# A change to a kernel

A Trainium2 kernel in raw Bass. Each change is traced through the code before it is run; then its result is given, and at the end why.

## The inputs

From the reference program:

~~~python
D_MODEL = 1024
BATCH = 1
SEQ = 1024
DEPTH = 1
DEC_BATCH = 8
DEC_SEQ = 8
PAST_LEN = 2048
PAGE_SIZE = 128
D_ATTN = D_MODEL // 2
D_CONV = D_MODEL - D_ATTN
HEAD_DIM = 64
N_HEADS = D_ATTN // HEAD_DIM
N_KV_HEADS = 2
KV_DIM = N_KV_HEADS * HEAD_DIM
WINDOW = 128
BLOCK = 128
CONV_WIDTH = 31
CONV_GROUPS = 8
MEM_LEN = 256
MEM_HEADS = 4
MEM_HEAD_DIM = D_MODEL // MEM_HEADS
N_GROUPS = 4
EXPERTS_PER_GROUP = 8
N_EXPERTS = N_GROUPS * EXPERTS_PER_GROUP
TOP_K = 2
D_EXPERT = D_MODEL // 4
D_IN = D_ATTN + 2 * KV_DIM + 2 * D_CONV
EPS = 1e-6
NEG_INF = -1e30
kernel_name = 'hymba_swa_conformer_hmoe_step'
~~~

The reference program's inputs, by name, type and shape:

~~~text
x_prompt: float32 [1, 1024, 1024]
x_sample: float32 [8, 8, 1024]
cache_swa_k: float32 [1, 8, 128, 2, 64]
cache_swa_v: float32 [1, 8, 128, 2, 64]
state_conv: float32 [1, 8, 30, 512]
cache_mem_k: float32 [1, 8, 256, 4, 256]
cache_mem_v: float32 [1, 8, 256, 4, 256]
mem_prompt: float32 [1, 256, 1024]
norm_mix_g: float32 [1, 1024]
w_in: float32 [1, 1024, 1792]
q_norm_g: float32 [1, 64]
k_norm_g: float32 [1, 64]
attn_sinks: float32 [1, 8]
conv_dw_w: float32 [1, 31, 512]
conv_dw_b: float32 [1, 512]
conv_ln_g: float32 [1, 512]
conv_ln_b: float32 [1, 512]
w_out: float32 [1, 1024, 1024]
norm_xa_g: float32 [1, 1024]
norm_mem_g: float32 [1, 1024]
w_mq: float32 [1, 1024, 1024]
w_mk: float32 [1, 1024, 1024]
w_mv: float32 [1, 1024, 1024]
mq_norm_g: float32 [1, 256]
mk_norm_g: float32 [1, 256]
w_mo: float32 [1, 1024, 1024]
norm_ffn_g: float32 [1, 1024]
w_router_group: float32 [1, 1024, 4]
b_router_group: float32 [1, 4]
w_router_expert: float32 [1, 1024, 32]
b_router_expert: float32 [1, 32]
w_exp_gate: float32 [1, 32, 1024, 256]
w_exp_up: float32 [1, 32, 1024, 256]
w_exp_down: float32 [1, 32, 256, 1024]
~~~

## The kernel

This version passes the check below. Parts that the changes do not touch are left out, as marked.

~~~python
import numpy as np
import concourse.bass as bass
from concourse import mybir
from contextlib import ExitStack
D = 1024
DC = D // 128
SEQ, DEC_B, DEC_T = 1024, 8, 8
NS = DEC_B * DEC_T
NTOK = SEQ + NS
HEADS, HD, KVH = 8, 64, 2
CONV, TAPS = 512, 31
CC = CONV // 128
PAST = TAPS - 1
DIN = 512 + 2 * 128 + 2 * CONV
MEM, MH, MHD = 256, 4, 256
NG, EPG = 4, 8
NE, FE = 32, 256
NT = 9
OVER = 16
NSLOT = NE + OVER
NB = NE + 1
# ... lines 22 to 27 stand in the diff
CONSTS = [("ident", 128), ("mean", 128), ("dist", 256), ("dist_s", 772), ("tri", 128), ("ones", 128),
          ("iota", 128), ("tri33", 33), ("tok", NT), ("thr", 8), ("o16", OVER)]
CAT = {}
_at = 0
for _n, _w in CONSTS:
    CAT[_n] = (_at, _at + _w)
    _at += _w
NCONST = _at
def shape_constants():
# ... lines 37 to 58 left out
    put("iota", np.tile(p[None, :], (128, 1)))
    put("tri33", (np.arange(32)[:, None] < np.arange(33)[None, :]) * 1.0)
    tok = np.zeros((128, NT))
# ... lines 62 to 65 left out
    put("thr", np.tile(128.0 * np.arange(1, 9)[None, :], (128, 1)))
    put("o16", np.tile(np.arange(OVER)[None, :], (128, 1)))
    return c
def rows_of(s):
    return NS if s == 0 else 128
def build(nc, i, o):
# ... lines 72 to 75 left out
    X = mybir.AxisListType.X
    ctx = ExitStack()
    with ctx:
# ... lines 79 to 82 left out
        W = sb("W", 38912)
        RIN, ROUT, RMQ, RMO = 0, 14336, 22528, 30720
        G = sb("G", 12800)
# ... lines 86 to 94 left out
        LG = sb("LG", NT * 36)
        WR = sb("WR", DC * 36)
        gates = sb("gates", 2 * NT)
        idxs = sb("idxs", 4, i32)
        rows_i = sb("rows_i", PASSES * 2 * NT, i32)
        idx_i = sb("idx_i", NSLOT, i32)
        eid_i = sb("eid_i", OVER + 1, i32)
        mhalf = sb("mhalf", 1)
        st = sb("st", 96)
        def view(base, off, *dims):
            n = int(np.prod(dims))
            v = base[:, off:off + n]
            if len(dims) == 2:
                return v.rearrange("p (a b) -> p a b", a=dims[0])
            if len(dims) == 3:
                return v.rearrange("p (a b c) -> p a b c", a=dims[0], b=dims[1])
            if len(dims) == 4:
                return v.rearrange("p (a b c d) -> p a b c d", a=dims[0], b=dims[1], c=dims[2])
            return v
# ... lines 114 to 121 left out
        XR = [view(G, 4096 + 1024 * r, D) for r in range(4)]
# ... lines 123 to 162 left out
        SQ2 = view(W, ROUT + 5120, D)
        MKB = [view(W, RIN + 2048 * r, 2, D) for r in range(2)]
        MVB = [view(W, RIN + 4096 + 2048 * r, 2, D) for r in range(2)] + MKB
        MKTB = [view(W, RIN + 8192 + 2048 * r, DC, MEM) for r in range(2)]
        QP2 = view(W, RIN + 12288, DEC_B, DC, 32)
# ... lines 168 to 196 stand in the diff
        WD = [view(W, a + 4096, 2, D) for a in SLOT]
        ZG = [view(W, ROUT + 1024 * r, D) for r in range(2)]
        HG = [view(W, ROUT + 2048 + 1024 * r, DC, 128) for r in range(2)]
        YB = [view(W, ROUT + 4096 + 1024 * r, D) for r in range(2)]
        EB = [view(W, ROUT + 6144 + 256 * r, FE) for r in range(2)]
        AB = [view(W, ROUT + 6656 + 256 * r, FE) for r in range(2)]
        AT = [view(W, ROUT + 7168 + 256 * r, 2, 128) for r in range(2)]
        XS = [view(G, a, D) for a in (0, 1024, 2048, 3072, 8192)] + [XR[s % 4] for s in range(5, NT)]
        CY = [view(W, a + 1024 * r, D) for a in (12288, 28672, 36864) for r in range(2)]
        B = [ctx.enter_context(nc.psum_tensor(f"bank{k}", [128, 512], f32)) for k in range(8)]
        x1_d = nc.dram_tensor("x1_scratch", [NTOK, D], f32).ap()
        x2_d = nc.dram_tensor("x2_scratch", [NTOK, D], f32).ap()
# ... lines 209 to 212 left out
        def tok_rows(t, s):
            return t[SEQ:NTOK, :] if s == 0 else t[(s - 1) * 128:s * 128, :]
# ... lines 215 to 220 left out
        M = {n: sem(n) for n in """c_in small_in wmk_in wmv_in win_in wout_in wmq_in wmo_in dist_in wr_in skv_in rconst_in
            moved_out vec_tdone vec_ready mhalf_ready mean_eps
            x_sq x_rs z_ready zt_done ht_ready
            mk_done mv_done mk_sq mk_ssq mk_rs mk_normed mkn_ready mv_ready mkt_done mktA_ready mktD_ready mem_out
            pq_done pub_done qn_ready kn_ready v_ready kvu_out
            ub_sig u_ready qT_done uT_done kT_done qT_ready uT_ready kT_ready
            skt_done skt_ready qp2_zero qp2_ready sst_done sst_ready
            sc_done s_ready nm_ready s_exp p_ready ptA_done ptD_done ptA_ready ptD_ready pvA_done pvD_done otA_ready ot2D_ready
# ... lines 229 to 237 stand in the diff
            "q2_ssq": ("qk_ssq", 2 + 2 * NT),
# ... lines 239 to 261 left out
            "mkbA_ready": ("skt_ready", 2),
# ... lines 263 to 273 stand in the diff
            "over_e": ("gu_exp", NB),
            "over_at": ("at_done", NB),
            "over_atr": ("at_ready", NB),
# ... lines 277 to 282 stand in the diff
        for name, first in ALIAS.items():
# ... lines 284 to 293 left out
        def bc(ap, n, axis):
            if axis == 2:
                return ap[:, :, None].to_broadcast([ap.shape[0], ap.shape[1], n])
            return ap[:, None, :].to_broadcast([ap.shape[0], n, ap.shape[1]])
# ... lines 298 to 308 left out
        def spread_pt(mt, b):
            dst = PTP[:, 2 * mt:2 * mt + 2, b, :].rearrange("p g (h q) -> p g h q", h=MH)[:, :, :, DEC_T * b:DEC_T * b + DEC_T]
# ... lines 311 to 321 left out
        def _(sp):
            kc = i["consts"]
# ... lines 324 to 367 left out
            for it in range(NT + 2):
# ... lines 369 to 405 left out
                if s3 == 6 or s3 == 7:
                    s = s3 - 6
                    sp.wait_ge(x1_out[s], 32)
                    sp.dma_start(XR[s][0:rows_of(s), :], tok_rows(x1_d, s)).then_inc(x1_in[s], 16)
# ... lines 410 to 415 left out
                sp.dma_start(MKB[b % 2], i["cache_mem_k"][0, b].rearrange("(h p) e d -> p h (e d)", p=128)).then_inc(mk_in[b % 2], 16)
# ... lines 417 to 422 stand in the diff
                    if s3 <= 4:
                        sp.wait_ge(x2_out[s3 % 4], 16 * (s3 // 4 + 1))
                    sp.dma_start(tok_rows(z3_d, s3), Z3[0:rows_of(s3), :]).then_inc(M["z3_out"], 16)
                if 2 <= it + 2 < NT:
                    k = (it + 2) % 4
                    if it + 2 == 3:
                        sp.wait_ge(x1_out[3], 32)
                    sp.dma_start(XR[k], tok_rows(x1_d, it + 2)).then_inc(x1_in[k], 16)
# ... lines 431 to 438 left out
                if 0 <= s2 < NT:
                    sp.wait_ge(M["x2_ready"], AFTER["x2_ready"] + 2 * s2 + 2)
                    if s2 <= 4:
                        sp.dma_start(tok_rows(x2_d, s2), XR[s2 % 4][0:rows_of(s2), :]).then_inc(x2_out[s2 % 4], 16)
# ... lines 443 to 446 left out
                if s1 == NT - 1:
                    sp.wait_ge(M["mq_done"], AFTER["mq_done"] + 2 * NT)
# ... lines 449 to 466 stand in the diff
                elif n + 4 == NE:
                    first = sp.value_load(eid_i[0:1, 0:1], min_val=0, max_val=NE - 1)
                    load_expert(sp, first, 0, wexp_in[0])
            total = sp.value_load(eid_i[0:1, OVER:OVER + 1], min_val=0, max_val=OVER)
# ... lines 471 to 477 left out
            for s in range(NT):
                sp.wait_ge(M["cy_used"], 2 * NT * (PASSES - 1) + 2 * s + 2)
                dst = o["y_s"].rearrange("b t d -> (b t) d") if s == 0 else o["y_p"][0, (s - 1) * 128:s * 128, :]
# ... lines 481 to 486 left out
        def _(pool):
# ... lines 488 to 546 left out
            pool.wait_ge(M["route_ready"], 1)
            pool.wait_ge(M["z3_out"], 16 * NT)
            for n in range(2):
                gather(idx_i[:, n:n + 1], zg_in[n], ZG[n])
            for n in range(NB - 2):
                pool.wait_ge(M["zt4_done"], 2 * n + 2)
                gather(idx_i[:, n + 2:n + 3], zg_in[n % 2], ZG[n % 2])
# ... lines 554 to 560 stand in the diff
            for n in range(NB - 2, NE):
                for q in comb_at(n):
                    gather_y(q)
            pool.wait_ge(zg_in[0], 16 * (NE // 2 + 1))
            pool.wait_ge(M["zt4_done"], 2 * NB)
            total = pool.value_load(eid_i[0:1, OVER:OVER + 1], min_val=0, max_val=OVER)
            with pool.Fori(1, OVER) as n:
                with pool.If(total > n):
                    pool.tensor_copy(idxs[:, 0:1], idx_i[:, bass.ds(n + NE, 1)]).then_inc(M["idx_copied"], 1)
                    pool.wait_ge(M["idx_copied"], n)
                    pool.sem_inc(M["gather_go"], 1)
# ... lines 572 to 578 left out
        def _(pe):
# ... lines 580 to 786 left out
            def turn_memory(b):
                pe.wait_ge(mk_in[b % 2], 16 * (b // 2 + 1))
                for mt in range(2):
                    for half, (got, done) in enumerate((("mkbA_ready", "mkb_tA"), ("mkbD_ready", "mkb_tD"))):
                        if b:
                            pe.wait_ge(M[got], AFTER[got] + 2 * b + mt - 1)
                        bank = B[(4 if mt == 0 else 0) + half]
                        for c in range(4):
# ... lines 795 to 803 stand in the diff
                        pe.wait_ge(M["pt2A_ready"], AFTER["pt2A_ready"] + s1 - 1)
# ... lines 805 to 853 left out
                if 0 <= s2 < NT:
# ... lines 855 to 857 left out
                    for mt in range(2):
# ... lines 859 to 861 left out
                        else:
# ... lines 863 to 868 stand in the diff
# ... lines 869 to 882 left out
                    else:
                        for c in range(DC):
                            for mt in range(2):
# ... lines 886 to 892 stand in the diff
                        for c in range(4):
# ... lines 894 to 899 stand in the diff
# ... lines 900 to 902 left out
                if 0 <= s2 < NT:
                    if s2 == 0:
                        pe.wait_ge(M["wmo_in"], 64)
# ... lines 906 to 928 stand in the diff
# ... lines 929 to 941 left out
            def expert_step(n):
                p = n % 2
                if n + 1 < NB:
                    pe.wait_ge(M["hg_ready"], n * 2 + 4)
                    pe.wait_ge(wexp_in[(n + 1) % 4], ((n + 1) // 4 + 1) * 48)
                    if n:
                        pe.wait_ge(M["ab_ready"], n)
                    gate_up((n + 1) % 4, 1 - p).then_inc(M["gu_done"], 1)
                if n + 2 < NB:
# ... lines 951 to 960 stand in the diff
                for mm in down(n % 4, p):
                    mm.then_inc(M["dn_done"], 1)
            pe.wait_ge(M["route_ready"], 1)
            for mm in turn_rows(0, 0, zg_in[0], 16):
                mm.then_inc(M["zt4_done"], 1)
            pe.wait_ge(M["hg_ready"], 2)
            pe.wait_ge(wexp_in[0], 48)
            gate_up(0, 0).then_inc(M["gu_done"], 1)
# ... lines 969 to 992 left out
        def _(act):
# ... lines 994 to 1018 left out
            for it in range(NT + 2):
# ... lines 1020 to 1094 left out
                if s1 < NT:
                    nxt = s1 + 1
# ... lines 1097 to 1115 left out
            for it in range(NT + 2):
# ... lines 1117 to 1128 left out
                if 0 <= s2 < NT:
# ... lines 1130 to 1143 left out
                    if s2 == 0:
                        act.wait_ge(M["ptp_zero"], 1)
                        for b in range(4):
                            dst, src = spread_pt(0, b)
# ... lines 1148 to 1150 left out
                        dst, src = gather_ot(0)
# ... lines 1152 to 1157 left out
                if s1 < NT:
                    n1 = rows_of(s1)
                    act.wait_ge(M["zt_done"], 2 * (s1 + NT + 3))
                    for half in range(2):
                        act.wait_ge(M["mq_done"], AFTER["mq_done"] + 2 * s1 + half + 1)
                        act.activation(Z[0:n1, 512 * half:512 * half + 512], B[4 + half][0:n1, :], ACT.Square).then_inc(M["q2_sq"], 1)
                if s1 + 1 < NT:
                    nxt = s1 + 1
                    act.wait_ge(x1_in[nxt % 4], 16 * (nxt // 4 + 1))
# ... lines 1167 to 1178 stand in the diff
                act.activation(EB[p], B[2 + p][:, 0:FE], ACT.Silu).then_inc(M["gu_exp"], 1)
                act.wait_ge(M["at_done"], n + 1)
                act.activation(AT[p], B[4 + p][:, 0:256].rearrange("p (c t) -> p c t", c=2), ACT.Copy).then_inc(M["at_ready"], 1)
                if n >= 2:
                    act.wait_ge(y_out[p], (n // 2) * 16)
                act.wait_ge(M["dn_done"], n * 2 + 1)
                act.activation(YB[p][:, 0:512], B[6][:, :], ACT.Copy).then_inc(M["yb_readyA"], 1)
# ... lines 1186 to 1198 left out
        def _(dve):
            steps = [0]
            def link(ins):
                steps[0] += 1
                ins.then_inc(M["dve"], 1)
                dve.wait_ge(M["dve"], steps[0])
# ... lines 1205 to 1244 left out
                dve.tensor_tensor(MK_N, MK_N, bc(GMK, MH, 1), ALU.mult).then_inc(M["mkn_ready"], 1)
                dve.wait_ge(M["mkt_done"], 2 * m + 2)
                dve.tensor_copy(MKT[:, 4:8, m * 128:(m + 1) * 128], B[7][:, :].rearrange("p (c t) -> p c t", c=4)).then_inc(M["mktD_ready"], 1)
# ... lines 1248 to 1265 left out
            for it in range(NT + 2):
# ... lines 1267 to 1395 left out
                if 0 <= s3:
                    xr = XR[(s3 + 2) % 4]
                    for half in range(2):
                        dve.wait_ge(M["wo_done"], 2 * s3 + half + 1)
                        cols = slice(512 * half, 512 * half + 512)
                        dve.tensor_tensor(xr[0:n3, cols], B[half][0:n3, :], xr[0:n3, cols], ALU.add).then_inc(M["x1_ready"], 1)
                if 0 <= s2 < NT:
                    conv_taps(s2, CUTS[6], CC * TAPS)
                    if s2 + 1 < NT:
                        dve.wait_ge(M["conv_tap"], CC * TAPS * (s2 + 1))
                        if s2 == 0:
# ... lines 1407 to 1415 stand in the diff
                    take_hT(s1 + NT + 2, n1, V_XA)
                if 0 <= s2 < NT:
# ... lines 1418 to 1425 left out
                    if s2 == 0:
# ... lines 1427 to 1431 left out
                        for b in range(DEC_B):
                            for mt in range(2):
                                dve.wait_ge(M["mkb_tD"], AFTER["mkb_tD"] + 2 * b + mt + 1)
# ... lines 1435 to 1441 stand in the diff
                        dve.wait_ge(M["z3_out"], 16 * s3)
                        dve.wait_ge(M["z3t_done"], 2 * s3)
                    dve.tensor_scalar(Z3[0:n3, :], XR[s3 % 4][0:n3, :], st[0:n3, 41:42], None, ALU.mult).then_inc(M["z3_ready"], 1)
                if 0 <= s2 < NT:
                    if s2 == 0:
# ... lines 1447 to 1454 left out
                        for b in range(4):
                            dst, src = spread_pt(1, b)
# ... lines 1457 to 1461 left out
                        dst, src = gather_ot(1)
                        dve.tensor_copy(dst, src).then_inc(M["ot2D_ready"], 1)
                    else:
# ... lines 1465 to 1469 left out
                        dve.wait_ge(M["dve"], steps[0])
                        dve.tensor_scalar(st[0:n2, 50:54], st[0:n2, 42:46], -MSCALE, None, ALU.mult).then_inc(M["nm2_ready"], 1)
                        dve.wait_ge(M["s2_exp"], AFTER["s2_exp"] + 4 * s2 + 4)
                        link(dve.reciprocal(st[0:n2, 82:86], st[0:n2, 58:62]))
                        dve.tensor_tensor(S2[0:n2, :, :], S2[0:n2, :, :], bc(st[0:n2, 82:86], MEM, 2), ALU.mult).then_inc(M["p2_ready"], 1)
                        dve.wait_ge(M["pt2D_done"], AFTER["pt2D_done"] + s2 + 1)
# ... lines 1476 to 1491 stand in the diff
                    dve.tensor_tensor(LG[0:n3, 36 * s3:36 * s3 + 36], B[2][0:n3, 0:36], br_bc[0:n3, :], ALU.add).then_inc(M["lg_ready"], 1)
                if s1 < NT:
# ... lines 1494 to 1496 left out
                    dve.tensor_reduce(st[0:n1, 32:36], Z[0:n1, :].rearrange("p (h d) -> p h d", h=MH), X, ALU.add).then_inc(M["q2_ssq"], 1)
                    dve.wait_ge(M["q2_ssq"], AFTER["q2_ssq"] + s1 + 1)
                    if s1 + 1 < NT:
                        norm_z(s1 + NT + 3, rows_of(s1 + 1), XR[(s1 + 1) % 4])
                    dve.wait_ge(M["q2_rs"], AFTER["q2_rs"] + s1 + 1)
                    if s1:
                        dve.wait_ge(M["q2T_done"], AFTER["q2T_done"] + 2 * s1)
# ... lines 1504 to 1605 stand in the diff
                    dve.tensor_tensor(buf[:, 4 * half:4 * half + 4, :], B[half][:, :].rearrange("p (c t) -> p c t", c=4), gain(V_FFN + 4 * half, 4), ALU.mult).then_inc(ready, 1)
            def activate(p, e, a):
                return dve.tensor_tensor(a, B[2 + p][:, FE:2 * FE], e, ALU.mult)
            def combine(q):
# ... lines 1610 to 1613 left out
                if q:
                    dve.wait_ge(M["cy_used"], q)
                dve.scalar_tensor_tensor(XS[s][0:n, :], CY[q % CRING][0:n, :], gm[0:n, at:at + 1], XS[s][0:n, :],
                                         ALU.mult, ALU.add).then_inc(M["cy_used"], 1)
            def expert_step(n):
                p = n % 2
                dve.wait_ge(M["gu_exp"], n + 1)
                if n >= 2:
                    dve.wait_ge(M["at_done"], n - 1)
# ... lines 1623 to 1629 stand in the diff
                    take_rows(None, HG[p], M["zt4_done"], n * 2 + 5, M["hg_ready"])
                if n >= 2:
# ... lines 1632 to 1637 stand in the diff
                expert_step(n)
            total = dve.value_load(eid_i[0:1, OVER:OVER + 1], min_val=0, max_val=OVER)
            with dve.Fori(1, OVER) as n:
                with dve.If(total > n):
                    take_rows(None, HG[0], M["over_t"], n * 2 + (2 * NB - 1), M["over_h"])
                    dve.wait_ge(M["over_e"], AFTER["over_e"] + n)
                    activate(0, EB[0], AB[0]).then_inc(M["ab_ready"], 1)
                    dve.wait_ge(y_out[0], n * 16 + 8 * NE)
# ... lines 1646 to 1657 left out
def kernel(**inputs):
# ... lines 1659 to 1668 left out
    i["consts"] = nc.dram_tensor("in_consts", (128, NCONST), f32, kind="ExternalInput").ap()
# ... lines 1670 to 1674 left out
~~~

## The check

Each version is built for the chip and then run in the instruction-level simulator with its race detector on. The run must end, and the outputs must be finite and agree with the reference within bounds. A version can fail by a data race, a semaphore race, a deadlock, NaN or inf, wrong values, a read of memory that it has not written, or a refusal by the build. The simulator fills memory that was never written with NaN and refuses most reads of bytes that still belong to an earlier tile.

## Change 1, to the kernel above

~~~diff
--- before.py
+++ after.py
@@ -22,6 +22,7 @@
 PASSES, PER_PASS = 4, 8
 CRING = 6
 PAD_TOK, PAD_ROW = 4096.0, 60000.0
+OVER_AT = 5
 EPS = 1e-6
 MASKED = 1e30
 SCALE, MSCALE = HD ** -0.5, MHD ** -0.5
@@ -168,29 +169,33 @@
         S2S = view(W, ROUT, 2, MEM)
         OS = view(W, ROUT + 512, 2, MHD)
         PTP = view(W, ROUT + 3072, 4, 4, 128)
-        SQ3 = view(W, ROUT + 6144, D)
-        RC = G[:, 0:NCONST - CAT["tri"][0]]
+        RC = W[:, ROUT + 7680:ROUT + 7680 + NCONST - CAT["tri"][0]]
         def rc(name):
             lo = CAT[name][0] - CAT["tri"][0]
             return RC[:, lo:lo + CAT[name][1] - CAT[name][0]]
         tri, ones, iota, tri33, tok, thr, o16 = (rc(n) for n in ("tri", "ones", "iota", "tri33", "tok", "thr", "o16"))
-        _r = [512]
+        LG3 = view(LG, 0, NT, 36)
+        _t = [ROUT + 6144]
+        def tt(*dims):
+            v = view(W, _t[0], *dims)
+            _t[0] += int(np.prod(dims))
+            return v
+        down8, T_TOP, T_KEY, T_OG, T_SEL, T_O = tt(8), tt(4), tt(EPG), tt(NG), tt(EPG), tt(2, EPG)
+        RO, RP3, RM, RR, RQ, IDXA = tt(2, NE), tt(2, NE), tt(NE), tt(2, 128), tt(2, NE), tt(NE)
+        assert _t[0] <= ROUT + 7680 and NCONST - CAT["tri"][0] <= 450
+        RA = view(W, ROUT + 8130, NE)
+        _r = [0]
         def rt(*dims):
             v = view(G, _r[0], *dims)
             _r[0] += int(np.prod(dims))
             return v
-        down8, R_M1, R_M2, RT9, R_T9, R_PG, R_E2 = rt(8), rt(NT), rt(NT), rt(NT), rt(NT), rt(NT), rt(NT)
-        R_OG, R_K4, R_EG = rt(NT, NG), rt(NT, NG), rt(NT, NG)
-        R_SEL, R_T8, R_K8, R_O1, R_O2 = (rt(NT, EPG) for _ in range(5))
-        RO, RP3 = rt(2 * NT, NE), rt(2 * NT, NE)
-        RM3, RA3 = rt(NT, NE), rt(NT, NE)
-        RM, RA = RM3.rearrange("p t e -> p (t e)"), RA3.rearrange("p t e -> p (t e)")
-        RTOT, R_CNT, R_GT, ROV, RBASE = rt(NE), rt(1), rt(8), rt(128), rt(33)
+        R_T9, R_PG, R_E2, R_EG = rt(NT), rt(NT), rt(NT), rt(NT, NG)
+        R_CNT, R_GT, ROV, RBASE = rt(1), rt(8), rt(128), rt(33)
         R_RANK, R_EXP, R_BASE, R_FL, R_ROW = (rt(2 * NT) for _ in range(5))
-        RG8, RE3, R_EID = rt(2 * NT, 8), rt(OVER, NE), rt(OVER)
+        RE2, RG8, RE3, R_EID = rt(2 * NT, NE), rt(2 * NT, 8), rt(OVER, NE), rt(OVER)
         R_GE, R_PM = rt(PASSES + 1, 2 * NT), rt(PASSES, 2 * NT)
         assert _r[0] <= 4096
-        RR, RQ = view(G, 9216, 2 * NT, 128), view(G, 11520, 2 * NT, NSLOT)
+        RRO, RQO = view(G, 9216, 2 * NT, 128), view(G, 11520, 2 * NT, OVER)
         gm = dwT[:, 0:PASSES * 2 * NT]
         SLOT = [0, 6144, RMQ, RMO]
         WGU = [view(W, a, DC, 2 * FE) for a in SLOT]
@@ -229,9 +234,9 @@
             conv_tap halo ln1_done xc_ready ln_sq ln_diag ln3_done ln2_done lnr_ready ln_rs v_act ln_sig ct_ready wo_done x1_ready
             mkb_used mvb_used ptp_zero os_ready oT_done
             z3_sq z3_rs z3_ready z3_out z3t_done h3_ready rt_done lg_ready
-            r_arg r_exp ex_chain r_pref route_ready
-            idx_copied gather_go zt4_done hg_ready gu_done gu_exp ab_ready at_done at_ready dn_done yb_readyA yb_readyD
-            comb_ready cy_used xs_in y_done dve""".split()}
+            r_tot r_cnt r_ov r_base r_arg route_ready over_ready
+            idx_copied zt4_done hg_ready gu_done gu_exp ab_ready at_done at_ready dn_done yb_readyA yb_readyD
+            cy_used xs_in y_done dve""".split()}
         AFTER, ALIAS = {}, {}
         for name, (first, count) in {
             "q2_sq": ("qk_sq", 4 + 2 * NT),
@@ -263,11 +268,6 @@
             "mkb_tA": ("skt_done", 2),
             "mkb_tD": ("sst_done", 2),
             "mkbD_ready": ("halo", NT - 1),
-            "r_mask": ("r_arg", 2),
-            "r_ov": ("r_arg", 3),
-            "r_rows": ("r_arg", 4),
-            "r_base": ("r_pref", 1),
-            "r_table": ("r_pref", 2),
             "over_t": ("zt4_done", 2 * NB),
             "over_h": ("hg_ready", 2 * NB),
             "over_gu": ("gu_done", NB),
@@ -277,6 +277,13 @@
             "over_dn": ("dn_done", 2 * NB),
             "over_yA": ("yb_readyA", NB),
             "over_yD": ("yb_readyD", NB),
+            "gather_go": ("mhalf_ready", 1),
+            "r_hot": ("mk_normed", 4),
+            "r_rank": ("mkt_done", 4),
+            "r_rows": ("mkn_ready", 2),
+            "r_acc": ("mktD_ready", 2),
+            "r_table": ("vec_tdone", 1),
+            "r_exp": ("sst_ready", 2),
         }.items():
             AFTER[name] = count
             ALIAS[name] = first
@@ -417,6 +424,7 @@
             for it in range(NT + 2):
                 s1, s2, s3 = it, it - 1, it - 2
                 if it == 0:
+                    sp.dma_start(RC, kc[:, CAT["tri"][0]:NCONST]).then_inc(M["rconst_in"], 16)
                     sp.wait_ge(x1_out[2], 48)
                 if s3 >= 0:
                     sp.wait_ge(M["z3_ready"], s3 + 1)
@@ -449,18 +457,16 @@
                     load_expert(sp, 2, 2, wexp_in[2])
             sp.wait_ge(M["mo_done"], AFTER["mo_done"] + 2 * NT)
             load_expert(sp, 3, 3, wexp_in[3])
-            r0 = CAT["tri"][0]
-            sp.wait_ge(M["x2_ready"], AFTER["x2_ready"] + 2 * NT)
-            sp.dma_start(RC, kc[:, r0:NCONST]).then_inc(M["rconst_in"], 16)
             def store_y(n):
                 sp.wait_ge(M["yb_readyA"], n + 1)
                 sp.wait_ge(M["yb_readyD"], n + 1)
                 g = min(n // PER_PASS, PASSES - 1)
                 sp.dma_start(y_d[g][(n - PER_PASS * g) * 128:(n - PER_PASS * g + 1) * 128, :], YB[n % 2]).then_inc(y_out[n % 2], 16)
-            sp.wait_ge(M["comb_ready"], 1)
-            for s in range(5):
-                sp.dma_start(XS[s][0:rows_of(s), :], tok_rows(x2_d, s)).then_inc(M["xs_in"], 16)
             for n in range(NB):
+                if n == OVER_AT + 2:
+                    sp.wait_ge(M["over_ready"], 1)
+                    for s in range(5):
+                        sp.dma_start(XS[s][0:rows_of(s), :], tok_rows(x2_d, s)).then_inc(M["xs_in"], 16)
                 store_y(n)
                 if n + 4 < NE:
                     load_expert(sp, n + 4, n % 4, wexp_in[n % 4])
@@ -554,7 +560,7 @@
                 for q in comb_at(n):
                     if q % (2 * NT) == 0:
                         g = q // (2 * NT)
-                        pool.wait_ge(M["comb_ready"], 1)
+                        pool.wait_ge(M["over_ready"], 1)
                         for p in range(2):
                             pool.wait_ge(y_out[p], 16 * (PER_PASS // 2) * (g + 1))
                     gather_y(q)
@@ -795,9 +801,22 @@
                             k = 4 * half + c
                             mm = pe.transpose(bank[:, c * 128:(c + 1) * 128], MKB[b % 2][:, mt, k * 128:(k + 1) * 128], ident)
                         mm.then_inc(M[done], 1)
+            def route_rank(s4):
+                n4 = rows_of(s4)
+                pe.wait_ge(M["r_hot"], AFTER["r_hot"] + s4 + 1)
+                mm = pe.matmul(B[3][0:n4, 0:NE], tri[0:n4, 0:n4], RM[0:n4, :], start=True, stop=(s4 == 0))
+                if s4:
+                    mm = pe.matmul(B[3][:, 0:NE], ones, RA, start=False, stop=True)
+                mm.then_inc(M["r_rank"], 1)
+            def route_table(s4):
+                n4 = rows_of(s4)
+                pe.wait_ge(M["r_rows"], AFTER["r_rows"] + s4 + 1)
+                for k in range(2):
+                    mm = pe.matmul(B[3][:, 64:64 + NE], RR[0:n4, k, :], RQ[0:n4, k, :], start=(k == 0), stop=(k == 1))
+                mm.then_inc(M["r_table"], 1)
             pe.wait_ge(M["x1_ready"], 2 * NT)
-            for it in range(NT + 2):
-                s1, s2, s3 = it, it - 1, it - 2
+            for it in range(NT + 3):
+                s1, s2, s3, s4 = it, it - 1, it - 2, it - 3
                 if s1 < NT:
                     n1 = rows_of(s1)
                     if s1 >= 2:
@@ -863,6 +882,8 @@
                             for h in range(MH):
                                 mm = pe.transpose(B[mt][:, h * 128:h * 128 + n2], S2[0:n2, h, mt * 128:(mt + 1) * 128], ident[0:n2, 0:n2])
                         mm.then_inc(M["pt2A_done" if mt == 0 else "pt2D_done"], 1)
+                    if s4 >= 0:
+                        route_rank(s4)
                     pe.wait_ge(M["pt2A_ready"], AFTER["pt2A_ready"] + s2 + 1)
                     pe.wait_ge(M["pt2D_ready"], AFTER["pt2D_ready"] + s2 + 1)
                     if s2 == 0:
@@ -886,7 +907,12 @@
                                 mm = pe.matmul(B[6 + c // 4][:, (c % 4) * 128:(c % 4) * 128 + 128], MV[:, mt, c * 128:(c + 1) * 128], PT2[:, mt, c // 2, :], start=(mt == 0), stop=(mt == 1))
                             if c % 4 == 3:
                                 mm.then_inc(M["pv2A_done" if c == 3 else "pv2D_done"], 1)
-                if 0 <= s3:
+                if s2 >= NT:
+                    pe.wait_ge(M["x2_ready"], AFTER["x2_ready"] + 2 * NT)
+                    route_rank(s4)
+                if s4 >= 0 and s3 != NT - 1:
+                    route_table(s4)
+                if 0 <= s3 < NT:
                     n3 = rows_of(s3)
                     pe.wait_ge(M["z3_ready"], s3 + 1)
                     for half in range(2):
@@ -894,6 +920,8 @@
                             k = 4 * half + c
                             mm = pe.transpose(B[half][:, c * 128:c * 128 + n3], Z3[0:n3, k * 128:(k + 1) * 128], ident[0:n3, 0:n3])
                         mm.then_inc(M["z3t_done"], 1)
+                    if s3 == NT - 1:
+                        route_table(s4)
                     pe.wait_ge(M["h3_ready"], 2 * s3 + 2)
                     pe.wait_ge(M["wr_in"], 32)
                     wr = view(WR, 0, DC, 36)
@@ -906,23 +934,17 @@
                     pe.wait_ge(M["ot2A_ready"], AFTER["ot2A_ready"] + s2 + 1)
                     pe.wait_ge(M["ot2D_ready"], s2 + 1)
                     for half in (1, 0):
+                        if half == 1 and s4 >= 0:
+                            pe.wait_ge(M["r_acc"], AFTER["r_acc"] + s4 + 1)
                         if half == 0 and s3 >= 0:
                             pe.wait_ge(M["lg_ready"], s3 + 1)
                         for c in range(DC):
                             mm = pe.matmul(B[2 + half][0:n2, :], OT2[:, c, 0:n2], w_mo[:, c, 512 * half:512 * half + 512], start=(c == 0), stop=(c == DC - 1))
                         mm.then_inc(M["mo_done"], 1)
-            pe.wait_ge(M["r_mask"], AFTER["r_mask"] + 1)
-            pe.wait_ge(M["lg_ready"], NT)
-            pe.wait_ge(M["rconst_in"], 16)
-            pe.matmul(B[0][:, 0:288], tri, RM, start=True, stop=False)
-            pe.matmul(B[0][:, 0:288], ones, RA, start=False, stop=True)
-            pe.matmul(B[1][0:32, 0:1], RTOT, ones[:, 0:1], start=True, stop=True).then_inc(M["r_pref"], 1)
-            pe.wait_ge(M["r_ov"], AFTER["r_ov"] + 1)
-            pe.matmul(B[1][:, 64:97], ROV[0:32, :], tri33[0:32, :], start=True, stop=True).then_inc(M["r_base"], 1)
-            pe.wait_ge(M["r_rows"], AFTER["r_rows"] + 1)
-            for k in range(2 * NT):
-                mm = pe.matmul(B[2][:, 0:NSLOT], RR[:, k, :], RQ[:, k, :], start=(k == 0), stop=(k == 2 * NT - 1))
-            mm.then_inc(M["r_table"], 1)
+            pe.wait_ge(M["r_tot"], 1)
+            pe.matmul(B[5][0:32, 256:257], RA, ones[:, 0:1], start=True, stop=True).then_inc(M["r_cnt"], 1)
+            pe.wait_ge(M["r_ov"], 1)
+            pe.matmul(B[5][:, 320:353], ROV[0:32, :], tri33[0:32, :], start=True, stop=True).then_inc(M["r_base"], 1)
             def turn_rows(n, u, rows_in, count, banks=(0, 1)):
                 pe.wait_ge(rows_in, count)
                 for half in range(2):
@@ -951,10 +973,17 @@
                     for mm in turn_rows(n, p, zg_in[p], (n // 2 + 2) * 16):
                         mm.then_inc(M["zt4_done"], 1)
                 pe.wait_ge(M["ab_ready"], n + 1)
+                if n == OVER_AT + 1:
+                    pe.wait_ge(M["over_ready"], 1)
                 for c in range(2):
                     mm = pe.transpose(B[4 + p][:, c * 128:(c + 1) * 128], AB[p][:, c * 128:(c + 1) * 128], ident)
                 mm.then_inc(M["at_done"], 1)
                 pe.wait_ge(M["at_ready"], n + 1)
+                if n == OVER_AT:
+                    pe.wait_ge(M["r_rows"], AFTER["r_rows"] + NT + 1)
+                    for k in range(2 * NT):
+                        mm = pe.matmul(B[5 - p][:, 256:256 + OVER], RRO[:, k, :], RQO[:, k, :], start=(k == 0), stop=(k == 2 * NT - 1))
+                    mm.then_inc(M["r_table"], 1)
                 if n:
                     pe.wait_ge(M["yb_readyA"], n)
                     pe.wait_ge(M["yb_readyD"], n)
@@ -1167,12 +1196,11 @@
                     if s3 >= 0:
                         act.wait_ge(M["z3_sq"], s3 + 1)
                     act.wait_ge(M["x_sq"], nxt + NT + 2)
-                    act.activation(SQ3[0:rows_of(nxt), :], XR[nxt % 4][0:rows_of(nxt), :], ACT.Square,
+                    act.activation(SQ2[0:rows_of(nxt), :], XR[nxt % 4][0:rows_of(nxt), :], ACT.Square,
                                    accum_out=st[0:rows_of(nxt), (nxt + NT + 2) % 2:(nxt + NT + 2) % 2 + 1]).then_inc(M["x_sq"], 1)
             act.wait_ge(M["r_arg"], 1)
-            act.activation(R_EG, R_EG, ACT.Exp).then_inc(M["r_exp"], 1)
-            act.wait_ge(M["r_arg"], 2)
-            act.activation(R_E2, R_E2, ACT.Exp).then_inc(M["r_exp"], 1)
+            act.activation(R_EG, LG3[:, :, 0:NG], ACT.Exp).then_inc(M["r_exp"], 1)
+            act.activation(R_E2, LG3[:, :, 4], ACT.Exp).then_inc(M["r_exp"], 1)
             def expert_step(n):
                 p = n % 2
                 act.wait_ge(M["gu_done"], n + 1)
@@ -1407,9 +1435,63 @@
                             dve.memset(UT[1][:, :, 0:PAST], 0.0).then_inc(M["halo"], 1)
                         else:
                             dve.tensor_copy(UT[(s2 + 1) % 2][:, :, 0:PAST], UT[s2 % 2][:, :, 128:128 + PAST]).then_inc(M["halo"], 1)
+            def route_hot(s3):
+                n = rows_of(s3)
+                lg, top, key, sel = LG[0:n, 36 * s3:36 * s3 + 36], T_TOP[0:n, :], T_KEY[0:n, :], T_SEL[0:n, :]
+                og = T_OG[0:n, :]
+                def first_max(oh, x, best, w):
+                    link(dve.tensor_reduce(best, x, X, ALU.max))
+                    link(dve.scalar_tensor_tensor(key[:, 0:w], x, best, down8[0:n, 8 - w:8], ALU.is_equal, ALU.mult))
+                    link(dve.tensor_reduce(top[:, 3:4], key[:, 0:w], X, ALU.max))
+                    link(dve.tensor_scalar(oh, key[:, 0:w], top[:, 3:4], None, ALU.is_equal))
+                if s3 == 0:
+                    dve.wait_ge(M["rconst_in"], 16)
+                    link(dve.memset(RA, 0.0))
+                    link(dve.tensor_scalar(down8, iota[:, 0:8], -1.0, 8.0, ALU.mult, ALU.add))
+                dve.wait_ge(M["lg_ready"], s3 + 1)
+                first_max(og, lg[:, 0:NG], top[:, 0:1], NG)
+                link(dve.tensor_scalar(lg[:, 0:NG], lg[:, 0:NG], top[:, 0:1], None, ALU.subtract))
+                link(dve.tensor_scalar(sel, lg[:, NG:NG + EPG], og[:, 0:1], None, ALU.mult))
+                for g in range(1, NG):
+                    link(dve.scalar_tensor_tensor(sel, lg[:, NG + EPG * g:NG + EPG * g + EPG], og[:, g:g + 1], sel, ALU.mult, ALU.add))
+                first_max(T_O[0:n, 0, :], sel, top[:, 1:2], EPG)
+                link(dve.scalar_tensor_tensor(sel, T_O[0:n, 0, :], -3e38, sel, ALU.mult, ALU.add))
+                first_max(T_O[0:n, 1, :], sel, top[:, 2:3], EPG)
+                for k in range(2):
+                    link(dve.tensor_tensor(RO[0:n, k, :].rearrange("p (g e) -> p g e", g=NG), bc(og, EPG, 2), bc(T_O[0:n, k, :], NG, 1), ALU.mult))
+                dve.tensor_tensor(RM[0:n, :], RO[0:n, 0, :], RO[0:n, 1, :], ALU.add).then_inc(M["r_hot"], 1)
+                dve.tensor_tensor(lg[:, 4:5], top[:, 2:3], top[:, 1:2], ALU.subtract).then_inc(M["dve"], 1)
+                steps[0] += 1
+            def route_rows(s4):
+                n = rows_of(s4)
+                keep = LG[0:n, 36 * s4 + 5:36 * s4 + 9]
+                dve.wait_ge(M["r_rank"], AFTER["r_rank"] + s4 + 1)
+                link(dve.tensor_tensor(RP3[0:n], RO[0:n], bc(B[3][0:n, 0:NE], 2, 1), ALU.mult))
+                link(dve.tensor_reduce(keep[:, 0:2], RP3[0:n], X, ALU.add))
+                for k in range(2):
+                    link(dve.tensor_scalar(RR[0:n, k, :], iota[0:n, :], keep[:, k:k + 1], None, ALU.is_equal))
+                dve.tensor_scalar(RQ[0:n], RO[0:n], tok[0:n, s4:s4 + 1], None, ALU.mult).then_inc(M["r_rows"], 1)
+                a = dve.tensor_tensor(RA[0:n, :], RA[0:n, :], RM[0:n, :], ALU.add)
+                if s4 == NT - 1:
+                    a.then_inc(M["r_tot"], 1)
+                else:
+                    link(a)
+                link(dve.tensor_tensor(RP3[0:n], RO[0:n], bc(iota[0:n, 0:NE], 2, 1), ALU.mult))
+                link(dve.tensor_reduce(keep[:, 2:4], RP3[0:n], X, ALU.add))
+            def route_add(s4):
+                dve.wait_ge(M["r_table"], AFTER["r_table"] + s4 + 1)
+                got = B[3][:, 64:64 + NE]
+                if s4 == 0:
+                    link(dve.tensor_scalar(IDXA, got, PAD_TOK, None, ALU.add))
+                else:
+                    link(dve.tensor_tensor(IDXA, IDXA, got, ALU.add))
+                if s4 == NT - 1:
+                    dve.tensor_copy(idx_i[:, 0:NE], IDXA).then_inc(M["route_ready"], 1)
+                else:
+                    dve.sem_inc(M["r_acc"], 1)
             norm_z(NT + 2, rows_of(0), XR[0])
-            for it in range(NT + 2):
-                s1, s2, s3 = it, it - 1, it - 2
+            for it in range(NT + 3):
+                s1, s2, s3, s4 = it, it - 1, it - 2, it - 3
                 if s1 < NT:
                     n1 = rows_of(s1)
                     dve.wait_ge(M["mq_done"], AFTER["mq_done"] + 2 * s1) if s1 else dve.wait_ge(M["pua_done"], AFTER["pua_done"] + NT)
@@ -1435,7 +1517,7 @@
                                 if b >= 2:
                                     dve.wait_ge(M["mkb_used"], b - 1)
                                 dve.tensor_copy(MKTB[b % 2][:, 4:8, mt * 128:(mt + 1) * 128], B[5 if mt == 0 else 1][:, :].rearrange("p (c t) -> p c t", c=4)).then_inc(M["mkbD_ready"], 1)
-                if 0 <= s3:
+                if 0 <= s3 < NT:
                     n3 = rows_of(s3)
                     dve.wait_ge(M["z3_rs"], s3 + 1)
                     if s3:
@@ -1476,16 +1558,23 @@
                         if s2 >= 2:
                             dve.wait_ge(M["pv2D_done"], AFTER["pv2D_done"] + s2 - 1)
                         dve.tensor_copy(PT2[:, 1, :, 0:n2], B[1][:, :].rearrange("p (h t) -> p h t", h=4)[:, :, 0:n2]).then_inc(M["pt2D_ready"], 1)
+                        if s4 >= 0:
+                            route_rows(s4)
                         dve.wait_ge(M["pv2D_done"], AFTER["pv2D_done"] + s2)
                         dve.wait_ge(M["mo_done"], AFTER["mo_done"] + 2 * s2)
                         dve.tensor_copy(OT2[:, 4:8, 0:n2], B[7][:, :].rearrange("p (c t) -> p c t", c=4)[:, :, 0:n2]).then_inc(M["ot2D_ready"], 1)
-                if 0 <= s3:
+                if s2 >= NT:
+                    route_rows(s4)
+                if 0 <= s3 < NT:
                     for half in range(2):
                         dve.wait_ge(M["z3t_done"], 2 * s3 + half + 1)
                         if s3:
                             dve.wait_ge(M["rt_done"], s3)
                         src = B[half][:, :].rearrange("p (c t) -> p c t", c=4)[:, :, 0:n3]
                         dve.tensor_tensor(H3[:, 4 * half:4 * half + 4, 0:n3], src, gain(V_FFN + 4 * half, 4, n3), ALU.mult).then_inc(M["h3_ready"], 1)
+                if s4 >= 0:
+                    route_add(s4)
+                if 0 <= s3 < NT:
                     dve.wait_ge(M["rt_done"], s3 + 1)
                     if s3 == 0:
                         dve.wait_ge(M["moved_out"], 64)
@@ -1504,102 +1593,87 @@
                     for half in range(2):
                         dve.tensor_tensor(QN2[0:n1, 2 * half:2 * half + 2, :], B[4 + half][0:n1, :].rearrange("p (h d) -> p h d", h=2),
                                           bc(st[0:n1, 36 + 2 * half:38 + 2 * half], MHD, 2), ALU.mult).then_inc(M["q2n_ready"], 1)
+                if 0 <= s3 < NT:
+                    route_hot(s3)
                 if 0 <= s2 < NT:
                     xr = XR[s2 % 4]
                     for k, half in enumerate((1, 0)):
                         dve.wait_ge(M["mo_done"], AFTER["mo_done"] + 2 * s2 + k + 1)
                         cols = slice(512 * half, 512 * half + 512)
                         dve.tensor_tensor(xr[0:n2, cols], B[2 + half][0:n2, :], xr[0:n2, cols], ALU.add).then_inc(M["x2_ready"], 1)
-            dve.wait_ge(M["rconst_in"], 16)
-            dve.wait_ge(M["lg_ready"], NT)
-            lg = view(LG, 0, NT, 36)
-            lgG, lgE = lg[:, :, 0:NG], lg[:, :, NG:36].rearrange("p t (g k) -> p t g k", g=NG)
-            def first_max(oh, key, x, top, n):
-                link(dve.tensor_reduce(top, x, X, ALU.max))
-                link(dve.tensor_tensor(key, x, bc(top, n, 2), ALU.is_equal))
-                link(dve.tensor_tensor(key, key, bc(down8[:, 8 - n:8], NT, 1), ALU.mult))
-                link(dve.tensor_reduce(RT9, key, X, ALU.max))
-                link(dve.tensor_tensor(oh, key, bc(RT9, n, 2), ALU.is_equal))
-            link(dve.tensor_scalar(down8, iota[:, 0:8], -1.0, 8.0, ALU.mult, ALU.add))
-            first_max(R_OG, R_K4, lgG, R_M1, NG)
-            dve.tensor_tensor(R_EG, lgG, bc(R_M1, NG, 2), ALU.subtract).then_inc(M["r_arg"], 1)
-            dve.wait_ge(M["r_exp"], 1)
-            link(dve.tensor_reduce(R_PG, R_EG, X, ALU.add))
-            link(dve.reciprocal(R_PG, R_PG))
-            for g in range(NG):
-                src = bc(R_OG[:, :, g], EPG, 2)
-                if g == 0:
-                    link(dve.tensor_tensor(R_SEL, lgE[:, :, g, :], src, ALU.mult))
-                else:
-                    link(dve.tensor_tensor(R_T8, lgE[:, :, g, :], src, ALU.mult))
-                    link(dve.tensor_tensor(R_SEL, R_SEL, R_T8, ALU.add))
-            first_max(R_O1, R_K8, R_SEL, R_M1, EPG)
-            link(dve.scalar_tensor_tensor(R_SEL, R_O1, -3e38, R_SEL, ALU.mult, ALU.add))
-            first_max(R_O2, R_K8, R_SEL, R_M2, EPG)
-            dve.tensor_tensor(R_E2, R_M2, R_M1, ALU.subtract).then_inc(M["r_arg"], 1)
-            dve.wait_ge(M["r_exp"], 2)
-            link(dve.tensor_scalar(R_T9, R_E2, 1.0, None, ALU.add))
-            link(dve.reciprocal(R_T9, R_T9))
-            link(dve.tensor_tensor(gates[:, 0:NT], R_T9, R_PG, ALU.mult))
-            link(dve.tensor_tensor(gates[:, NT:2 * NT], gates[:, 0:NT], R_E2, ALU.mult))
-            for k, oh in enumerate((R_O1, R_O2)):
-                for g in range(NG):
-                    dst = RO[:, k * NT:(k + 1) * NT, g * EPG:(g + 1) * EPG]
-                    link(dve.tensor_tensor(dst, oh, bc(R_OG[:, :, g], EPG, 2), ALU.mult))
-            for k in range(2):
-                link(dve.memset(RO[64:128, k * NT, :], 0.0))
-            link(dve.tensor_tensor(RM3, RO[:, 0:NT, :], RO[:, NT:2 * NT, :], ALU.add))
-            link(dve.memset(RA3[:, 0, :], 0.0))
-            for s in range(1, NT):
-                link(dve.tensor_tensor(RA3[:, s, :], RA3[:, s - 1, :], RM3[:, s - 1, :], ALU.add))
-            dve.tensor_tensor(RTOT, RA3[:, NT - 1, :], RM3[:, NT - 1, :], ALU.add).then_inc(M["r_mask"], 1)
-            dve.wait_ge(M["r_pref"], 1)
-            link(dve.tensor_copy(R_CNT[0:32, :], B[1][0:32, 0:1]))
-            link(dve.tensor_scalar(R_GT[0:32, :], thr[0:32, :], R_CNT[0:32, :], None, ALU.is_lt))
-            link(dve.tensor_reduce(R_CNT[0:32, :], R_GT[0:32, :], X, ALU.add))
-            dve.tensor_copy(ROV[0:32, :], R_CNT[0:32, 0:1].to_broadcast([32, 128])).then_inc(M["r_ov"], 1)
-            for k in range(2):
-                link(dve.tensor_tensor(RP3[:, k * NT:(k + 1) * NT, :], RO[:, k * NT:(k + 1) * NT, :],
-                                       B[0][:, 0:288].rearrange("p (t e) -> p t e", t=NT), ALU.mult))
-            link(dve.tensor_reduce(R_RANK, RP3, X, ALU.add))
-            link(dve.tensor_tensor(RP3, RO, bc(iota[:, 0:NE], 2 * NT, 1), ALU.mult))
-            link(dve.tensor_reduce(R_EXP, RP3, X, ALU.add))
-            dve.wait_ge(M["r_base"], AFTER["r_base"] + 1)
-            link(dve.tensor_copy(RBASE, B[1][:, 64:97]))
-            link(dve.tensor_tensor(RP3, RO, bc(RBASE[:, 0:NE], 2 * NT, 1), ALU.mult))
-            link(dve.tensor_reduce(R_BASE, RP3, X, ALU.add))
-            link(dve.tensor_tensor(RG8, bc(R_RANK, 8, 2), bc(thr, 2 * NT, 1), ALU.is_ge))
-            link(dve.tensor_reduce(R_FL, RG8, X, ALU.add))
-            link(dve.scalar_tensor_tensor(R_ROW, R_FL, -128.0, R_RANK, ALU.mult, ALU.add))
-            link(dve.tensor_tensor(R_BASE, R_BASE, R_FL, ALU.add))
-            link(dve.tensor_scalar(R_BASE, R_BASE, float(NE - 1), None, ALU.add))
-            link(dve.tensor_tensor(R_BASE, R_BASE, R_EXP, ALU.subtract))
-            link(dve.tensor_scalar(R_FL, R_FL, 1.0, None, ALU.min))
-            link(dve.tensor_tensor(R_BASE, R_BASE, R_FL, ALU.mult))
-            link(dve.tensor_tensor(R_EXP, R_EXP, R_BASE, ALU.add))
-            link(dve.scalar_tensor_tensor(R_RANK, R_EXP, 128.0, R_ROW, ALU.mult, ALU.add))
-            for k in range(2 * NT):
-                dve.tensor_scalar(RR[:, k, :], iota, R_ROW[:, k:k + 1], None, ALU.is_equal)
-                a = dve.tensor_scalar(RQ[:, k, :], iota[:, 0:NSLOT], R_EXP[:, k:k + 1], tok[:, k % NT:k % NT + 1], ALU.is_equal, ALU.mult)
-            a.then_inc(M["r_rows"], 1)
-            link(dve.tensor_tensor(RE3, bc(o16, NE, 2), bc(RBASE[:, 1:33], OVER, 1), ALU.is_ge))
-            link(dve.tensor_reduce(R_EID, RE3, X, ALU.add))
-            link(dve.tensor_scalar(R_EID, R_EID, float(NE - 1), None, ALU.min))
-            link(dve.tensor_copy(eid_i[:, 0:OVER], R_EID))
-            link(dve.tensor_copy(eid_i[:, OVER:OVER + 1], RBASE[:, 32:33]))
-            dve.wait_ge(M["r_table"], AFTER["r_table"] + 1)
-            dve.tensor_scalar(idx_i[:, :], B[2][:, 0:NSLOT], PAD_TOK, None, ALU.add).then_inc(M["route_ready"], 1)
-            link(dve.memset(R_GE[:, 0, :], 1.0))
-            link(dve.memset(R_GE[:, PASSES, :], 0.0))
-            for g in range(1, PASSES):
-                link(dve.tensor_scalar(R_GE[:, g, :], R_RANK, float(PER_PASS * 128 * g), None, ALU.is_ge))
-            link(dve.tensor_tensor(R_PM, R_GE[:, 0:PASSES, :], R_GE[:, 1:PASSES + 1, :], ALU.subtract))
-            link(dve.tensor_tensor(view(gm, 0, PASSES, 2 * NT), R_PM, bc(gates[:, :], PASSES, 1), ALU.mult))
-            link(dve.tensor_scalar(R_RANK, R_RANK, -PAD_ROW, None, ALU.add))
-            link(dve.tensor_tensor(R_PM, R_PM, bc(R_RANK, PASSES, 1), ALU.mult))
-            for g in range(PASSES):
-                a = dve.tensor_scalar(view(rows_i, 0, PASSES, 2 * NT)[:, g, :], R_PM[:, g, :], PAD_ROW - PER_PASS * 128 * g, None, ALU.add)
-            a.then_inc(M["comb_ready"], 1)
+            def route_bases():
+                dve.wait_ge(M["r_cnt"], 1)
+                link(dve.tensor_copy(R_CNT[0:32, :], B[5][0:32, 256:257]))
+                link(dve.tensor_scalar(R_GT[0:32, :], thr[0:32, :], R_CNT[0:32, :], None, ALU.is_lt))
+                link(dve.tensor_reduce(R_CNT[0:32, :], R_GT[0:32, :], X, ALU.add))
+                dve.tensor_copy(ROV[0:32, :], R_CNT[0:32, 0:1].to_broadcast([32, 128])).then_inc(M["r_ov"], 1)
+                dve.wait_ge(M["r_base"], 1)
+                link(dve.tensor_copy(RBASE, B[5][:, 320:353]))
+            def route_gates():
+                dve.wait_ge(M["r_exp"], AFTER["r_exp"] + 2)
+                link(dve.tensor_reduce(R_PG, R_EG, X, ALU.add))
+                link(dve.reciprocal(R_PG, R_PG))
+                link(dve.tensor_scalar(R_T9, R_E2, 1.0, None, ALU.add))
+                link(dve.reciprocal(R_T9, R_T9))
+                link(dve.tensor_tensor(gates[:, 0:NT], R_T9, R_PG, ALU.mult))
+                link(dve.tensor_tensor(gates[:, NT:2 * NT], gates[:, 0:NT], R_E2, ALU.mult))
+            def route_slots():
+                link(dve.tensor_copy(R_RANK.rearrange("p (k t) -> p t k", k=2), LG3[:, :, 5:7]))
+                link(dve.tensor_copy(R_EXP.rearrange("p (k t) -> p t k", k=2), LG3[:, :, 7:9]))
+                link(dve.tensor_tensor(RE2, bc(iota[:, 0:NE], 2 * NT, 1), bc(R_EXP, NE, 2), ALU.is_equal))
+                link(dve.tensor_tensor(RE2, RE2, bc(RBASE[:, 0:NE], 2 * NT, 1), ALU.mult))
+                link(dve.tensor_reduce(R_BASE, RE2, X, ALU.add))
+                link(dve.tensor_tensor(RG8, bc(R_RANK, 8, 2), bc(thr, 2 * NT, 1), ALU.is_ge))
+                link(dve.tensor_reduce(R_FL, RG8, X, ALU.add))
+                link(dve.scalar_tensor_tensor(R_ROW, R_FL, -128.0, R_RANK, ALU.mult, ALU.add))
+                link(dve.tensor_tensor(R_BASE, R_BASE, R_FL, ALU.add))
+                link(dve.tensor_scalar(R_BASE, R_BASE, float(NE - 1), None, ALU.add))
+                link(dve.tensor_tensor(R_BASE, R_BASE, R_EXP, ALU.subtract))
+                link(dve.tensor_scalar(R_FL, R_FL, 1.0, None, ALU.min))
+                link(dve.tensor_tensor(R_BASE, R_BASE, R_FL, ALU.mult))
+                link(dve.tensor_tensor(R_EXP, R_EXP, R_BASE, ALU.add))
+                link(dve.scalar_tensor_tensor(R_RANK, R_EXP, 128.0, R_ROW, ALU.mult, ALU.add))
+                link(dve.tensor_scalar(R_EXP, R_EXP, float(-NE), None, ALU.add))
+            def route_over(k0, k1):
+                for k in range(k0, k1):
+                    dve.tensor_scalar(RRO[:, k, :], iota, R_ROW[:, k:k + 1], None, ALU.is_equal)
+                    a = dve.tensor_scalar(RQO[:, k, :], o16, R_EXP[:, k:k + 1], tok[:, k % NT:k % NT + 1], ALU.is_equal, ALU.mult)
+                if k1 == 2 * NT:
+                    a.then_inc(M["r_rows"], 1)
+            def route_eids():
+                link(dve.tensor_tensor(RE3, bc(o16, NE, 2), bc(RBASE[:, 1:33], OVER, 1), ALU.is_ge))
+                link(dve.tensor_reduce(R_EID, RE3, X, ALU.add))
+                link(dve.tensor_scalar(R_EID, R_EID, float(NE - 1), None, ALU.min))
+                link(dve.tensor_copy(eid_i[:, 0:OVER], R_EID))
+                link(dve.tensor_copy(eid_i[:, OVER:OVER + 1], RBASE[:, 32:33]))
+            def route_passes():
+                link(dve.memset(R_GE[:, 0, :], 1.0))
+                link(dve.memset(R_GE[:, PASSES, :], 0.0))
+                for g in range(1, PASSES):
+                    link(dve.tensor_scalar(R_GE[:, g, :], R_RANK, float(PER_PASS * 128 * g), None, ALU.is_ge))
+                link(dve.tensor_tensor(R_PM, R_GE[:, 0:PASSES, :], R_GE[:, 1:PASSES + 1, :], ALU.subtract))
+                link(dve.tensor_tensor(view(gm, 0, PASSES, 2 * NT), R_PM, bc(gates[:, :], PASSES, 1), ALU.mult))
+                link(dve.tensor_scalar(R_RANK, R_RANK, -PAD_ROW, None, ALU.add))
+                link(dve.tensor_tensor(R_PM, R_PM, bc(R_RANK, PASSES, 1), ALU.mult))
+                for g in range(PASSES):
+                    link(dve.tensor_scalar(view(rows_i, 0, PASSES, 2 * NT)[:, g, :], R_PM[:, g, :], PAD_ROW - PER_PASS * 128 * g, None, ALU.add))
+            def route_rest(n):
+                if n == 0:
+                    route_gates()
+                elif n == 1:
+                    route_slots()
+                elif n == 2:
+                    route_over(0, NT)
+                elif n == 3:
+                    route_over(NT, 2 * NT)
+                elif n == 4:
+                    route_eids()
+                elif n == OVER_AT:
+                    route_passes()
+                    dve.wait_ge(M["r_table"], AFTER["r_table"] + NT + 1)
+                    dve.tensor_scalar(idx_i[:, NE:NSLOT], B[5 - n % 2][:, 256:256 + OVER], PAD_TOK, None, ALU.add).then_inc(M["over_ready"], 1)
+            dve.sem_inc(M["r_arg"], 1)
+            route_bases()
             def take_rows(banks, buf, done, count, ready):
                 for half in range(2):
                     dve.wait_ge(done, count + half)
@@ -1623,7 +1697,7 @@
                 activate(p, EB[p], AB[p]).then_inc(M["ab_ready"], 1)
                 for q in comb_at(n):
                     if q == 0:
-                        dve.wait_ge(M["comb_ready"], 1)
+                        dve.wait_ge(M["over_ready"], 1)
                         dve.wait_ge(M["xs_in"], 80)
                     combine(q)
                 if n + 2 < NB:
@@ -1632,6 +1706,7 @@
                     dve.wait_ge(y_out[p], (n // 2) * 16)
                 dve.wait_ge(M["dn_done"], n * 2 + 2)
                 dve.tensor_copy(YB[p][:, 512:1024], B[7][:, :]).then_inc(M["yb_readyD"], 1)
+                route_rest(n)
             take_rows(None, HG[0], M["zt4_done"], 1, M["hg_ready"])
             take_rows(None, HG[1], M["zt4_done"], 3, M["hg_ready"])
             for n in range(NB):
~~~

### Trace

1. Hunks in order.
   - `OVER_AT = 5` is added.
   - `RC` moves from G to W at `ROUT+7680`. New scratch sits at `ROUT+6144`, `RA` at `ROUT+8130`, and the G scratch is re-cut.
   - Semaphores: `r_tot r_cnt r_ov r_base over_ready` are new. `gather_go`, `r_hot`, `r_rank`, `r_rows`, `r_acc`, `r_table` and `r_exp` become aliases.
   - SP loads `RC` at `it == 0` and the `XS` rows at n = 7.
   - Pool waits on `over_ready`.
   - PE gains `route_rank` and `route_table` on `B[3]`, totals on `B[5]`, and the overflow table on `B[4]`.
   - ACT uses `SQ2` for `SQ3` and takes its exps from `LG3`.
   - DVE gains `route_hot/rows/add` in the loop and `route_rest(n)` in the expert steps.

2. Space. The small tiles take 8+4+8+4+8+16 = 48, then 64+64+32+256+64+32 = 512, so the end is `ROUT+6704`, under 7680. `RC` is 128·3+33+9+8+16 = 450 wide and ends at 8130. `RA` ends at 8162, under 8192. The G scratch ends at 1733. `RRO` spans 9216..11520 and `RQO` ends at 11808, under 12800. All fits.

3. Does the new scratch overlap live data? `PTP` ends at `ROUT+5120` and `SQ2` at `ROUT+6144`. In the expert phase `EB`, `AB` and `AT` cover 6144..7680, over the small tiles but not over `RC` or `RA`. ACT first writes `EB[0]` after `gu_done`, which needs `hg_ready`, which DVE raises after its last use of the tiles; PE's last reads precede `r_table`. `down8` is not read later, and `iota, thr, tok, o16` stay intact.

4. Is the early `RC` load ordered after the output weights in ROUT? It is issued before `sp.wait_ge(x1_out[2], 48)`. The order rests on SP having already waited for the last `x1_ready` in order to store x1; that store is left out. The printed lines show no conflict. DVE waits `rconst_in` at s3 = 0, and PE reaches `tri` only through `r_hot`, after that wait.

5. Semaphore counts. `r_acc` starts at 2: `mktD_ready` rises once for each of two m. `r_rank` starts at 4: the wait `2 * m + 2` ends at 4. `r_rows` starts at 2, from `mkn_ready`. Five semaphores are gained and `r_exp, ex_chain, r_pref, comb_ready, gather_go` go, so none is added. Does the offset of one hurt `gather_go`? Only `pool.sem_inc` is printed and any waiter is left out, within a path entered only when `total > n`. This stays open.

6. `route_hot(0)`, it = 2, n = 64. Every dependent pair goes through `link`. `sel` is complete before `lg[:, 4:5]` is overwritten, and columns 5:9 are overwritten only in `route_rows`. The unlinked write of column 4 raises `dve` and `steps[0] += 1`, so the next `link` includes it. Key weights for four groups are 4,3,2,1, so the first maximum wins.

7. Single buffers. it = 3: `route_rank(0)` reads `RM`; DVE's `route_rows(0)` waits `r_rank` 4+1 before using it, and `route_hot(1)` rewrites `RM` afterwards. `RA` is read before `r_rank` and added to afterwards. `RR` and `RQ` are rewritten in it = 4, after `route_add(0)` waited `r_table`. These are closed by `dve.wait_ge(M["r_rank"], ...)` and `dve.wait_ge(M["r_table"], ...)`.

8. Bank 3. In it = 3 `route_rank` follows the transposes of `S2`, which need `p2_ready` (the wait itself is left out). DVE raises that after the previous x2 add read `B[3]`; the Vector queue is strict FIFO and a held bank read precedes many linked steps. For s2 ≥ NT there is an explicit `x2_ready` wait. `route_table` writes columns 64:96 after `r_rows`, when the ranks have been read. `mo` with half = 1 waits `r_acc` s4+1, raised after the linked read of the table. The rank group is finished before the table's `start=True` clears bits, as the Trainium skill requires of groups sharing a bank and quadrant.

9. Cycle in a middle trip, it = 5 (s4 = 2)? PE: rank, PV, table, Z3 transposes, `h3_ready`. DVE: z3, pt2D copy, `route_rows`, `ot2D`, H3, `route_add`. Rank needs last trip's `r_hot`; the table needs `route_rows`, which needs only rank. At it = 10, PE does `route_rank(7)`, Z3 transposes, `route_table(7)`; DVE does z3, `route_rows(7)`, H3, `route_add(7)`. At it = 11, `route_rank(8)` needs `r_hot` 4+9, raised at it = 10 after `route_add(7)` read `B[3]`. No cycle appears.

10. After the loop. `r_tot` follows the last `RA` add; the count uses `B[5]` column 256 and the bases 320:353, both read before `hg_ready`. `dve.sem_inc(M["r_arg"], 1)` is a sequencer increment; could it run ahead of `LG` writes? Each of them was linked or is covered by a later link or by the `lg_ready` wait, so they are finished. ACT then writes `R_EG`, `R_E2`, and `route_gates` waits both.

11. Slot 0, partitions 64..127 of `LG`: the old routing read all 128 partitions of every column, so they were filled (the line is left out). Zeros there give rank 0, expert 0, and after `-NE` no match with `o16`. The numbers then agree with the removed `memset` form.

12. Overflow table. n = 3 raises `r_rows` to 2+10; PE at n = 5 waits that and writes `B[4]`, whose n = 4 contents ACT has copied. DVE at n = 5 waits `r_table` 1+10 and reads `B[4]` (5 − 1). PE at n = 6 waits `over_ready` before transposing into `B[4]`. PE's table precedes the `dn_done` that DVE needs, so no loop forms.

13. Late consumers. `idx_i` column 32 is gathered at n = 30, after pool met `over_ready`. SP reads `eid_i` at n = 28, after its wait at n = 7. `XS` overwrites G 0..4096 only after `over_ready`, when the routing scratch is dead. Pool needs eight stored experts before pass 0, so the first combine follows SP's n = 7. `rows_i` writes are linked first.

14. `SQ2`: the waits on `z3_sq` and `x_sq` precede the new write, so ACT's earlier scratch writes are finished.

15. Weighing. No printed line yields a failure. What stays open is the unseen waiters of `gather_go`, other aliases on the reused names, and the waits before the early `RC` load. The riskiest new access is sharing `B[3]` between `mo` and the routing, closed by the `r_acc` wait. A pass is expected.

Verdict before the run: it passes the check (chance of passing: 76 in 100).

### Result

The version passed the check. It also gave the right result on a Trainium2 chip.

## Why change 1 passed

A near version deadlocked:

~~~text
DeadlockException: Deadlock detected!
simulate(): machine quiescent with 5 timeline(s) still parked — deadlock:
  Core 0: SP waits for DVE, DVE waits for SP.
  The program has branches, so an instruction said to be still to come may never run.
  Core 0: SP is stuck at I-285 (DMACopy, kernel.py:467): over_ready (Sem201) is 0 and must be >= 1. DVE I-10386 (TensorScalarPtr, kernel.py:1673) would add 1, but comes 75 instructions after I-10281, where DVE is stuck.
[cut]
~~~

From that version to this one:

~~~diff
--- before.py
+++ after.py
@@ -463,8 +463,9 @@
                 g = min(n // PER_PASS, PASSES - 1)
                 sp.dma_start(y_d[g][(n - PER_PASS * g) * 128:(n - PER_PASS * g + 1) * 128, :], YB[n % 2]).then_inc(y_out[n % 2], 16)
-            sp.wait_ge(M["over_ready"], 1)
-            for s in range(5):
-                sp.dma_start(XS[s][0:rows_of(s), :], tok_rows(x2_d, s)).then_inc(M["xs_in"], 16)
             for n in range(NB):
+                if n == OVER_AT + 2:
+                    sp.wait_ge(M["over_ready"], 1)
+                    for s in range(5):
+                        sp.dma_start(XS[s][0:rows_of(s), :], tok_rows(x2_d, s)).then_inc(M["xs_in"], 16)
                 store_y(n)
                 if n + 4 < NE:
~~~

The place that could most easily break is the new placement of `over_ready`. DVE now raises it inside its own expert step 5, in `route_rest`. From step 2 on, that engine first meets `dve.wait_ge(y_out[p], (n // 2) * 16)`. At n = 2 this asks 16 of `y_out[0]`, which only SP's store of expert 0 provides; at n = 5 it asks 32 of `y_out[1]`, the stores of experts 1 and 3. SP must therefore be storing before `over_ready` exists.

`if n == OVER_AT + 2:` keeps that true. SP reaches the wait at n = 7, after storing experts 0 to 6. `store_y(6)` has already waited `yb_readyD` 7, which DVE raises after step 5. SP loads the `XS` rows before `store_y(7)`, and pool's first combine gather needs experts 0 to 7 stored.

The near version put the wait before the loop. Its message shows SP stuck on `over_ready` at 0 and DVE stuck at I-10281, 75 instructions before the increment I-10386. The printed part of the message does not name the semaphore at I-10281, but it says that DVE waits for SP. In the printed `expert_step` the only SP-raised semaphore that DVE meets before `over_ready` is `y_out`, first at n = 2, so I-10281 is read as that wait on `y_out[0]`. The deciding rule comes from the code: a wait must not stand ahead of the increments its own producer needs. Before the change, `comb_ready` was raised before any expert step, so the wait ahead of the loop was safe there.

The trace in hindsight. Step 13 came nearest to the cause: it placed SP's wait at n = 7 and ordered pool's first pass after eight stores. It did not run DVE's `y_out` wait at steps 2 to 5, so the cycle the near version shows was never tested. Step 12 followed PE and DVE through n = 5 without SP. The space totals (6704, 8162, 1733, 11808) and the semaphore offsets recount as written. Steps 4, 5, 8 and 11 rested partly on left-out lines; the run reported no fault there.

To carry over. When a semaphore's increment moves into a later loop step of one engine, list every wait that engine meets before it, and check that the engine waiting on the semaphore has already issued the work those waits need.
